# A change to a kernel

A Trainium2 kernel in Tile. Each change is traced through the code before it is run; then its result is given, and at the end why.

## The inputs

From the reference program:

~~~python
D_MODEL = 1024
BATCH = 1
SEQ = 128
DEPTH = 4
DEC_BATCH = 1
DEC_SEQ = 1024
PAST_LEN = 128
GRID_W = 64
N_MIXERS = 3
N_CONV_LAYERS = (DEPTH + 2) // 3
N_NA_LAYERS = (DEPTH + 1) // 3
N_SSD_LAYERS = DEPTH // 3
RMS_EPS = 1e-6
LN_EPS = 1e-5
CONF_WIDTH = D_MODEL
CONF_K = 31
NA_HEADS = 16
NA_HEAD_DIM = D_MODEL // NA_HEADS
NA_WIDTH = NA_HEADS * NA_HEAD_DIM
NA_KH_MAX = 8
NA_KW = 16
NA_QB = 16
NA_KB = NA_QB + NA_KW
ATTN_BLOCK = 128
NEG_INF = -1e30
SSD_INNER = 2 * D_MODEL
SSD_HEAD_DIM = 64
SSD_HEADS = SSD_INNER // SSD_HEAD_DIM
SSD_STATE = 128
SSD_GROUPS = 4
SSD_GN = SSD_GROUPS * SSD_STATE
SSD_CONV = 7
SSD_CHUNK = 128
kernel_name = "hybrid_diffusion_trunk_step"
F32 = jnp.float32
~~~

The reference program's inputs, by name, type and shape:

~~~text
x_prompt: float32 [1, 128, 1024]
x_sample: float32 [1, 1024, 1024]
cache_k: float32 [1, 1, 128, 16, 64]
cache_v: float32 [1, 1, 128, 16, 64]
state_ssm: float32 [1, 1, 2, 32, 64, 128]
c: float32 [1, 1024]
c_ctx: float32 [1024]
ada_w: float32 [4, 1024, 3072]
ada_b: float32 [4, 3072]
norm_w: float32 [4, 1024]
final_norm_w: float32 [1024]
conv_w_in: float32 [2, 1024, 3072]
conv_b_in: float32 [2, 3072]
conv_w_dw: float32 [2, 31, 1024]
conv_b_dw: float32 [2, 1024]
conv_ln_w: float32 [2, 1024]
conv_ln_b: float32 [2, 1024]
conv_w_out: float32 [2, 1024, 1024]
conv_b_out: float32 [2, 1024]
na_w_in: float32 [1, 1024, 4096]
na_rpb: float32 [1, 16, 15, 31]
na_w_out: float32 [1, 1024, 1024]
ssd_w_in: float32 [1, 1024, 5184]
ssd_w_conv: float32 [1, 7, 3072]
ssd_b_conv: float32 [1, 3072]
ssd_a_log: float32 [1, 2, 32]
ssd_dt_bias: float32 [1, 2, 32]
ssd_d: float32 [1, 32]
ssd_norm_w: float32 [1, 2048]
ssd_w_out: float32 [1, 2048, 1024]
~~~

## The kernel

This version passes the check below. Parts that the changes do not touch are left out, as marked.

~~~python
from contextlib import ExitStack
from itertools import chain
import concourse.bass as bass
import concourse.tile as tile
from concourse import mybir
from concourse.masks import make_identity
from concourse._compat import with_exitstack
F32 = mybir.dt.float32
F32R = mybir.dt.float32r
I32 = mybir.dt.int32
U8 = mybir.dt.uint8
AF = mybir.ActivationFunctionType
ALU = mybir.AluOpType
AX = mybir.AxisListType
PSUM = bass.MemoryType.PSUM
DRAM = bass.MemoryType.DRAM
P = 128
D = 1024
KT = D // P
CTX = 128
LAT = 1024
T = CTX + LAT
BW = 384
NB = T // BW
DEPTH = 4
CONV_K = 31
CPAD = CONV_K // 2
ULEN = CPAD + CTX + CPAD + LAT + CPAD
CLEN = CTX + CPAD + LAT
RMS_EPS = 1e-6
LN_EPS = 1e-5
NEG = -1e30
POOL_TAPS = 10, 10
POOL_LAST = 10, 10
STEPS_A_UNIT = 4
GENS_A_UNIT = 3
TAIL0 = ([(), (), (0,), (1,), (2,), (3,), (4,), (5, 6)], (7,), 0, 10)
TAIL3 = ([(), (), (0,), (1,), (2,), (3,), (4,), (5, 6)], (7,), 1, 10)
NCH = T // P
SH = 32
NG = 4
SCONV = 7
SPAD = SCONV // 2
SULEN = SPAD + CTX + SPAD + LAT + SPAD
SCLEN = CTX + SPAD + LAT
Z_FILL = 6
ITS_A_UNIT = 0.75
ITS_MAX = 2
W_OUT = 0, 0, 1
GATE_A_UNIT = 4
OUT_SCAN = 4
GATE_DVE = 4
YO = 3
XSD = 1
Z_UNITS = [(m, 0) for m in range(2 * KT)]
Z_UNITS += [(m, b) for m in range(2 * KT) for b in (1, 2) if b == 1 or m < 2 * KT - Z_FILL]
Z_UNITS += [(m, 2) for m in range(2 * KT - Z_FILL, 2 * KT)]
LAG = 4
# ... lines 59 to 63 left out
VEC_AT = 5
SSD_ADA = [[(2 * m, 2 * m + 1) for m in range(KT)], [(16 + m,) for m in range(KT)], [()] * KT]
XBC_ORDER = list(range(16, 20)) + list(range(16)) + list(range(20, 24))
TAIL = {0: TAIL0, 3: TAIL3}
REST = 4
VECS = [("c", KT), ("c_ctx", KT), ("ada_b", 24 * DEPTH), ("norm_w", KT * DEPTH), ("conv_b_in", 48), ("conv_b_dw", 16),
# ... lines 70 to 72 left out
VAR_MM = 2
NA_FIRST = (0, 1), (2,), (3,)
NA_NEXT = (3,), (2,), (0, 1)
NA_LAST = (2,), (), (0, 1)
STEPS_P = 15
STEPS_L = 11
def segs(b):
    return [(0, CTX, 1), (CTX, BW, 0)] if b == 0 else [(0, BW, 0)]
# ... lines 81 to 93 left out
def tok(b, s0):
    return b * BW + s0
GR, GG, GC = 16, 8, 8
GROUPS = [(0, 2), (2, 5), (5, 8)]
ROWS = [(0, 4), (4, 10), (10, 16)]
def cols_of_rows(a, b):
    return a.rearrange("p (r j c) -> p j r c", r=GR, j=GG)[:, GROUPS[b][0]:GROUPS[b][1]]
def rows_of_cols(a, b):
    return a.rearrange("p (j r c) -> p r j c", r=GR, j=GG)[:, ROWS[b][0]:ROWS[b][1]]
def like(order, a, b):
    if order is cols_of_rows:
        return a.rearrange("p (j r c) -> p j r c", r=GR, c=GC)
    return a.rearrange("p (r j c) -> p r j c", j=GG, c=GC)
def interleave(a, na, b, nb):
    done = [False, False]
    i = k = 0
    while not all(done):
        if not done[0] and (done[1] or i * nb <= k * na):
            done[0] = next(a, StopIteration) is StopIteration
            i += 1
        else:
            done[1] = next(b, StopIteration) is StopIteration
            k += 1
def part(gen, n):
    for _ in range(n):
        if next(gen, StopIteration) is StopIteration:
            return
        yield
def run(steps):
    for s in steps:
        s()
        yield
def also(a, b, n=1):
    for _ in a:
        for _ in part(b, n):
            pass
        yield
class Kern:
    def __init__(self, ctx, tc, A, O, depth):
        self.tc, self.nc, self.A, self.O = tc, tc.nc, A, O
        nc = self.nc
        self.const = ctx.enter_context(tc.tile_pool(name="const", bufs=1))
        self.blkp = ctx.enter_context(tc.tile_pool(name="blk", bufs=9))
        self.wraw = ctx.enter_context(tc.tile_pool(name="wraw", bufs=3))
        self.wsp = ctx.enter_context(tc.tile_pool(name="wsp", bufs=2))
        self.work = ctx.enter_context(tc.tile_pool(name="work", bufs=2))
        self.dram = ctx.enter_context(tc.tile_pool(name="dram", bufs=1, space=DRAM))
        self.mmp = ctx.enter_context(tc.tile_pool(name="mm", bufs=3, space=PSUM))
        self.xs = [A["x"]] + [self.dram.tile([P, KT, T], F32, name=f"xs{i}") for i in range(1, DEPTH)]
# ... lines 143 to 149 left out
    def blk(self, name, dt=F32):
        return self.blkp.tile([P, KT, BW], dt, name=name, tag="blk")
    def wk(self, tag, width=BW):
        return self.work.tile([P, 512], F32, name=tag, tag=tag, bufs=2)[:, :width]
    def mm(self, name="mm"):
        return self.mmp.tile([P, 512], F32, name=name, tag="mm")
    def setup(self):
        nc, A, const = self.nc, self.A, self.const
        self.ident = const.tile([P, P], F32, name="ident")
        make_identity(nc, self.ident)
        self.ones = const.tile([P, P], F32, name="ones")
# ... lines 161 to 165 left out
        self.vec = const.tile([P, off], F32, name="vec")
        self.load(self.vec[:, :VEC0], A["vec"][:, :VEC0])
        self.load(self.x_blk(0), self.x_in(0))
        self.sc = const.tile([P, KT, 32], F32, name="sc")
# ... lines 170 to 173 left out
        self.sel = const.tile([P, 2], F32, name="sel")
        nc.vector.tensor_reduce(
            out=self.sel, in_=self.ident.rearrange("p (g c) -> p c g", c=32)[:, 0:2, :], axis=AX.X, op=ALU.add)
        self.mod = [const.tile([P, 3 * KT, 2], F32, name=f"mod{l}") for l in range(DEPTH)]
        self.amul = [const.tile([P, KT, 2], F32, name=f"amul{l}") for l in range(DEPTH)]
    def load(self, out, in_):
        self.tc.keep_in_program_order(self.nc.sync.dma_start(out=out, in_=in_))
    def v(self, nm, i):
        o = self.voff[nm] + i
        return self.vec[:, o:o + 1]
    def ada_tile(self, l, i):
# ... lines 185 to 192 left out
        sb = self.work.tile([P, P], F32, name="ada_sb", tag="ada_sb", bufs=2)
        nc.scalar.copy(out=sb, in_=ps[:, :P])
        def end():
            self.ada_end = lambda: None
            ps2 = self.mm("ada_ps2")
            nc.tensor.matmul(ps2[:, 0:2], lhsT=sb, rhs=self.sel, start=True, stop=True)
            nc.vector.tensor_scalar(out=self.mod[l][:, i, :], in0=ps2[:, 0:2], scalar1=self.v("ada_b", l * 24 + i),
                                    scalar2=None, op0=ALU.add)
            if KT <= i < 2 * KT:
                nc.vector.tensor_scalar(out=self.amul[l][:, i - KT, :], in0=self.mod[l][:, i, :], scalar1=1.0,
                                        scalar2=self.v("norm_w", l * KT + i - KT), op0=ALU.add, op1=ALU.mult)
        self.ada_end = end
        self.defer(1, lambda: self.ada_end())
    def ada_gen(self, l, i0=0, i1=24):
        if l < self.depth:
            for i in range(i0, i1):
                self.ada_tile(l, i)
                yield
    def ada(self, l, i0, i1):
        for _ in self.ada_gen(l, i0, i1):
            pass
    def x_in(self, b):
        return self.xs[0][:, :, b * BW:(b + 1) * BW]
    def x_blk(self, b):
        self.xb.append(self.blk(f"x{b}"))
        return self.xb[b]
    def x_sums(self, b):
        self.acc.append(self.accp(b))
        for k in range(KT):
            self.sumsq(self.acc[b], self.xb[b][:, k, :], k)
    def accp(self, b):
        return self.work.tile([P, BW], F32, name=f"ssq{b}", tag="ssq", bufs=3)
    def sumsq(self, acc, x, k):
        nc = self.nc
        if k == 0:
            nc.scalar.activation(out=acc, in_=x, func=AF.Square)
        else:
            sq = self.wk("sq")
            nc.scalar.activation(out=sq, in_=x, func=AF.Square)
            nc.gpsimd.tensor_tensor(out=acc, in0=acc, in1=sq, op=ALU.add)
    def rstd(self, acc, n, eps, times=1.0):
        nc = self.nc
        ps = self.mm("st_ps")
        for j in range(3):
            nc.tensor.matmul(ps[:, j:j + 1], lhsT=acc[:, j * P:(j + 1) * P], rhs=self.ones[:, 0:1], start=True,
                             stop=True)
        return (yield from self.spread(self.rsqrt(ps[:, 0:3], n, eps), times))
    def rstd_row(self, row, n, eps):
        nc = self.nc
        ps = self.mm("st_ps")
        s = self.work.tile([P, BW], F32, name="row", tag="dg", bufs=1)
        nc.scalar.copy(out=s[0:1, :], in_=row[0:1, :])
        for j in range(3):
            nc.tensor.matmul(ps[:, j:j + 1], lhsT=s[0:1, j * P:(j + 1) * P], rhs=self.ones[0:1, 0:1], start=True,
                             stop=True)
        return (yield from self.spread(self.rsqrt(ps[:, 0:3], n, eps)))
    def rsqrt(self, x, n, eps):
        v = self.nc.vector
        t = lambda name: self.work.tile([P, 3], F32, name=name, tag=name, bufs=2)
# ... lines 252 to 262 left out
    def spread(self, y, times=1.0):
# ... lines 264 to 266 left out
        dg = self.work.tile([P, BW], F32, name="dg", tag="dg", bufs=1)
# ... lines 268 to 272 left out
        r = self.work.tile([P, BW], F32, name="rstd", tag="rstd", bufs=2)
# ... lines 274 to 332 left out
    def wload(self, i, pool=None):
        if i < len(self.specs) and i not in self.raws:
            src, width = self.specs[i]
            if pool:
                raw = pool.tile([P, KT, P], F32, name="raw0", tag="raw0", bufs=RAW0)
            else:
                raw = self.wraw.tile([P, KT, P], F32, name="raw", tag="raw")
            width = width or P
            d = self.nc.sync.dma_start(out=raw[:, :, :width], in_=src[:, :, :width])
            if i < 2 * KT + 2:
                self.tc.keep_in_program_order(d)
            self.raws[i] = raw
    def wsplit(self, i):
        if i < len(self.specs) and i not in self.split:
            nc = self.nc
            self.wload(i)
            width, raw = self.specs[i][1], self.raws.pop(i)
            wh = self.wsp.tile([P, KT, P], F32R, name="wh", tag="wh")
            wl = self.wsp.tile([P, KT, P], F32R, name="wl", tag="wl")
            s = raw[:, :, :width]
            nc.scalar.copy(out=wh[:, :, :width], in_=s)
            self.w_eng.tensor_tensor(out=wl[:, :, :width], in0=s, in1=wh[:, :, :width].bitcast(F32),
                                     op=ALU.subtract)
            self.split[i] = wh, wl
    def ahead(self, i):
        for k in (1, 2):
            if i + k not in self.split:
                self.wload(i + k)
        for k in (1, 2):
            if i + k < len(self.specs) and self.specs[i + k][1]:
                self.wsplit(i + k)
                break
    def wtake(self):
        i = self.wi
        self.wi += 1
        assert self.specs[i][1]
        self.wsplit(i)
        self.ahead(i)
        return self.split.pop(i)
    def rtake(self):
        i = self.wi
        self.wi += 1
        assert not self.specs[i][1]
        self.wload(i)
        raw = self.raws.pop(i)
        if i >= 2 * KT:
            self.ahead(i)
        return raw
    def unit(self, out, w, h, width=P, first=True, last=True):
        nc = self.nc
        (wh, wl), (hh, hl) = w, h
        for k in range(KT):
            f, l = first and k == 0, last and k == KT - 1
            nc.tensor.matmul(out, lhsT=wh[:, k, :width], rhs=hh[:, k, :], start=f, stop=False)
            nc.tensor.matmul(out, lhsT=wh[:, k, :width], rhs=hl[:, k, :], start=False, stop=False)
            nc.tensor.matmul(out, lhsT=wl[:, k, :width], rhs=hh[:, k, :], start=False, stop=l)
        self.tick()
    def defer(self, n, fn):
        self.pend.append([n, fn])
# ... lines 392 to 410 left out
    def flush(self):
        while self.trickle:
            self.trickle.pop(0)()
        while self.steps:
            self.steps.pop(0)()
        while self.pend or self.gens:
            due, self.pend = self.pend, []
            for e in due:
                e[1]()
            while self.gens:
                self.advance()
    def advance(self):
        if self.gens and next(self.gens[0], StopIteration) is StopIteration:
            self.gens.pop(0)
    def hb(self, h, b):
        while h[b] is None and self.gens:
            self.advance()
        while h[b] is None:
            self.pend.pop(0)[1]()
            while h[b] is None and self.gens:
                self.advance()
        return h[b]
    def out_begin(self, l, bias=None, pool=None):
# ... lines 434 to 437 left out
        if bias is not None:
            self.gb = self.work.tile([P, KT, 2], F32, name="gb", tag="gb", bufs=1)
# ... lines 440 to 443 left out
        if self.fin:
            self.fwp = pool
            self.fw = pool.tile([P, D], F32, name="fw", bufs=1)
            nc.scalar.dma_start(out=self.fw, in_=self.A["final_norm_w"].unsqueeze(0).broadcast_to([P, D]))
    def out_unit(self, l, m, b, w, g, xm, x0, order=None, stream=False):
# ... lines 449 to 465 left out
        xo = self.fwp.tile([P, BW], F32, name="fx", tag="fx", bufs=3) if self.fin else xm if stream else self.xb[b][:, m, :]
# ... lines 467 to 477 left out
    def out_proj(self, l, g, bias=None, order=None):
        nc = self.nc
        with self.tc.tile_pool(name="xm", bufs=2, reuse_waits="tile") as pool:
            self.out_begin(l, bias, pool)
            for grp in ((0, 1), (2,)):
                x0, x1 = (grp[0] * BW, (grp[-1] + 1) * BW) if order is None else (0, T)
                for ms in [(0, 1)] + [(m,) for m in range(2, KT)]:
                    w, xm = {}, {}
                    for m in ms:
                        w[m] = self.wtake()
                        xm[m] = pool.tile([P, x1 - x0], F32, name="xm", tag="xm", bufs=2)
# ... lines 489 to 496 left out
    def next_norm(self, l, b, x=None):
        h, x, a = self.h, x or self.xb[b], self.acc[b]
        if self.fin:
            self.defer(2, lambda: self.final_end(b, x, a))
        else:
            self.defer(1, lambda: self.gens.append(self.norm(l + 1, b, x, a, h)))
    def conv_layer(self, l, j, order):
        nc, tc, h = self.nc, self.tc, self.h
        with tc.tile_pool(name="cp", bufs=1, space=PSUM, reuse_waits="tile") as cp, ExitStack() as stack:
            cw = stack.enter_context(tc.tile_pool(name="cw", bufs=2, reuse_waits="tile"))
            close = stack.close
            up = [cw.tile([P, ULEN], F32, name=f"u{i}", bufs=1) for i in range(3)]
# ... lines 509 to 511 left out
            zd = self.dram.tile([P, KT, T], F32, name=f"zd{l}")
            def g_unit(m, b, w, sg):
                ps = self.mm("g_ps")
                self.unit(ps[:, :BW], w, self.hb(h, b))
                nc.scalar.activation(out=sg[:, b * BW:(b + 1) * BW], in_=ps[:, :BW], func=AF.Sigmoid,
                                     bias=self.v("conv_b_in", j * 24 + KT + m))
            def v_unit(m, b, w, sg, u):
                ps = self.mm("v_ps")
                self.unit(ps[:, :BW], w, self.hb(h, b))
                for s0, s1, c in segs(b):
                    o = tok(b, s0) + (CPAD if c else 2 * CPAD)
                    nc.vector.scalar_tensor_tensor(
                        out=u[:, o:o + s1 - s0], in0=ps[:, s0:s1], scalar=self.v("conv_b_in", j * 24 + m),
                        in1=sg[:, tok(b, s0):tok(b, s1)], op0=ALU.add, op1=ALU.mult)
            def z_tile(m):
                w = self.wtake()
                zt = cw.tile([P, T], F32, name="zt", tag="sg", bufs=2)
# ... lines 529 to 540 left out
            def sums(k, blocks):
                for b in blocks:
                    nc.tensor.matmul(s1[b][:, :BW], lhsT=self.ones, rhs=cb[b][:, k, :], start=(k == 0),
                                     stop=(k == KT - 1))
            tiles = conv_order(l)
            for t in tiles:
                m = t[-1]
                if t[0] == "g":
                    sg = cw.tile([P, T], F32, name="sg", tag="sg", bufs=2)
# ... lines 550 to 555 left out
                elif t[0] == "v":
# ... lines 557 to 565 left out
                    if m == 0:
                        cb += [self.blk(f"c{b}") for b in range(NB)]
                        s1 += [cp.tile([P, 512], F32, name="s1", tag="s1", bufs=2) for _ in range(2)]
# ... lines 569 to 591 left out
            with tc.tile_pool(name="lz", bufs=3, reuse_waits="tile") as self.lz:
# ... lines 593 to 596 left out
    def conv_norm(self, cp, b, j, c, s1, sums, zd, g):
        nc = self.nc
        if b == VAR_MM:
            self.var = cp.tile([P, 3 * 512], F32, name="var", tag="ca", bufs=1)
        if b < 2:
            sums(KT - 1, (b,))
        else:
            s1.append(cp.tile([P, 512], F32, name="s1", tag="s1", bufs=2))
            for k in range(KT):
                sums(k, (b,))
        mu = self.work.tile([P, BW], F32, name="mu", tag="rstd", bufs=2)
# ... lines 608 to 618 left out
        for k in range(KT):
            z = self.lz.tile([P, BW], F32, name="zk", tag="zk", bufs=3)
# ... lines 621 to 630 left out
    def dwconv(self, cw, cp, u, cb, j, m, order, split=False):
        nc = self.nc
        wt = lambda t: self.v("conv_w_dw", (j * CONV_K + t) * KT + m)
        ca = cp.tile([P, 3 * 512], F32, name="ca", tag="ca", bufs=1)[:, :CLEN]
        pa = cw.tile([P, CLEN], F32, name="pa", tag="pa", bufs=1)
        np_ = (POOL_LAST if m == KT - 1 else POOL_TAPS)[j]
        nd = CONV_K - np_
        def views(b):
            if b is None:
                return [lambda a: a]
            if order is None:
                return [lambda a: a[:, tok(b, 0) + (CPAD if b else 0):tok(b, BW) + CPAD]]
            lat = lambda a: a[:, CTX + CPAD:].rearrange("p (r x) -> p r x", r=GR)[
                :, :, GROUPS[b][0] * GC:GROUPS[b][1] * GC]
            return ([] if b else [lambda a: a[:, :CTX]]) + [lat]
        def pool(f, t):
            u_t, p = f(u[:, t:t + CLEN]), f(pa)
            if t == nd:
                nc.scalar.activation(out=p, in_=u_t, func=AF.Identity, scale=wt(t),
                                     bias=self.v("conv_b_dw", j * KT + m))
                return
            pt = f(cw.tile([P, CLEN], F32, name="pt", tag="pt", bufs=2))
            nc.scalar.activation(out=pt, in_=u_t, func=AF.Copy, scale=wt(t))
            nc.gpsimd.tensor_tensor(out=p, in0=p, in1=pt, op=ALU.add)
        def dve(f, t):
            u_t, c = f(u[:, t:t + CLEN]), f(ca)
            if t == 0:
                nc.vector.tensor_scalar(out=c, in0=u_t, scalar1=wt(t), scalar2=None, op0=ALU.mult)
            else:
                nc.vector.scalar_tensor_tensor(out=c, in0=u_t, scalar=wt(t), in1=c, op0=ALU.mult, op1=ALU.add)
        def end(b):
            for s0, s1, w in segs(b):
                i = slice(tok(b, s0) + (0 if w else CPAD), tok(b, s1) + (0 if w else CPAD))
                o, a0, a1 = cb[b][:, m, s0:s1], ca[:, i], pa[:, i]
                if order is not None and not w:
                    o = like(order, o, b)
                    a0, a1 = (order(a[:, CTX + CPAD:], b) for a in (ca, pa))
                nc.vector.tensor_tensor(out=o, in0=a0, in1=a1, op=ALU.add)
        def steps(b):
            out = []
            for i in range(nd):
                out += [lambda f=f, t=i: dve(f, t) for f in views(b)]
                for q in range(i * np_ // nd, (i + 1) * np_ // nd):
                    out += [lambda f=f, t=nd + q: pool(f, t) for f in views(b)]
            return out + [lambda c=c: end(c) for c in (range(NB) if b is None else (b,))]
        return [steps(b) for b in (range(NB) if split else (None,))]
    def na_layer(self, l, j):
        nc, tc, h = self.nc, self.tc, self.h
        with tc.tile_pool(name="nw", bufs=2, reuse_waits="tile") as nw, \
                tc.tile_pool(name="np", bufs=2, space=PSUM, reuse_waits="tile") as npp:
# ... lines 681 to 684 left out
            ck = self.wraw.tile([P, KT, P], F32, name="ck", tag="raw")
# ... lines 686 to 692 left out
            self.ks = nw.tile([P, 2, T], F32R, name="ks", tag="ks", bufs=1)
            self.qd = nw.tile([P, 2, T], F32R, name="qd", tag="qd", bufs=1)
            self.ql = nw.tile([P, T], F32R, name="ql", tag="ql", bufs=1)
            od = self.dram.tile([P, KT, T], F32, name=f"od{l}")
            g, og = [None] * NB, [None] * NB
            prev = None
            for p in range(KT):
                st = {}
                proj = self.na_proj(nw, p, l, j, st, prev)
                if prev is None:
# ... lines 703 to 705 left out
                    self.zero = self.bt[:, 2560:2560 + P]
                    nc.gpsimd.memset(self.zero, 0.0)
                    for n in range(3):
                        self.load_bias(0, n)
# ... lines 710 to 718 left out
    def na_tail(self, od, og, g):
        for b in range(NB):
            og[b] = self.blk(f"og{b}")
            g[b] = self.blk(f"gh{b}", F32R), self.blk(f"gl{b}", F32R)
            self.na_split(od, og, g, b, 0, KT - 1)
            yield
    def na_split(self, od, og, g, b, k0, k1):
        nc = self.nc
        nc.sync.dma_start(out=og[b][:, k0:k1, :], in_=od[:, k0:k1, b * BW:(b + 1) * BW])
        for k in range(k0, k1):
            self.split_to(g[b], k, og[b][:, k, :])
    def split_to(self, g, k, x):
        nc, (gh, gl) = self.nc, g
        nc.scalar.copy(out=gh[:, k, :], in_=x)
        (nc.vector if k == KT - 1 else nc.gpsimd).tensor_tensor(out=gl[:, k, :], in0=x, in1=gh[:, k, :].bitcast(F32),
                                                                op=ALU.subtract)
    def stack_keys(self, ps, ks, lo):
        nc = self.nc
        for hd, hs in enumerate((slice(0, 64), slice(64, 128))):
            nc.scalar.copy(out=ks[hs, hd], in_=ps[hs])
            nc.vector.tensor_tensor(out=lo[hs], in0=ps[hs], in1=ks[hs, hd].bitcast(F32), op=ALU.subtract)
        nc.sync.dma_start(out=ks[64:128, 0].bitcast(F32), in_=lo[0:64].bitcast(F32))
        nc.sync.dma_start(out=ks[0:64, 1].bitcast(F32), in_=lo[64:128].bitcast(F32))
    def stack_queries(self, ps, qd, ql):
        nc = self.nc
        for hd, hs in enumerate((slice(0, 64), slice(64, 128))):
            nc.scalar.mul(qd[hs, hd], ps[hs], 0.125)
            nc.vector.scalar_tensor_tensor(out=ql[hs], in0=ps[hs], scalar=0.125, in1=qd[hs, hd].bitcast(F32),
                                           op0=ALU.mult, op1=ALU.subtract)
        nc.sync.dma_start(out=qd[64:128, 0].bitcast(F32), in_=qd[0:64, 0].bitcast(F32))
        nc.sync.dma_start(out=qd[0:64, 1].bitcast(F32), in_=qd[64:128, 1].bitcast(F32))
    def load_bias(self, p, part):
        s0, s1 = ((0, 512), (512, 896), (896, 1280))[part]
        self.nc.sync.dma_start(out=self.bt[:, :2560].rearrange("p (h n) -> p h n", h=2)[:, :, s0:s1],
                               in_=self.A["na_bias"][0, p][:, :, s0:s1])
    def na_proj(self, nw, p, l, j, st, last):
        nc, h = self.nc, self.h
        zt = nw.tile([P, T], F32, name="zt", tag="zt", bufs=2)
        vk = nw.tile([P, T // P, P], F32, name="vk", tag="vk", bufs=2)
# ... lines 758 to 761 left out
        def unit(i, b, w):
# ... lines 763 to 773 left out
            elif i == 3:
                for s0, s1, c in segs(b):
# ... lines 776 to 778 left out
                    th = th2[b % 2][:, s0:s1]
                    nc.scalar.activation(out=th, in_=ps[:, s0:s1], func=AF.Tanh, scale=0.5)
                    nc.scalar.activation(out=th, in_=th, func=AF.Copy, scale=0.5, bias=0.5)
                    th = th if c else like(cols_of_rows, th, b)
                    nc.vector.tensor_tensor(out=o, in0=th, in1=a, op=ALU.mult)
# ... lines 784 to 787 left out
        def cache(n, t):
            nc.sync.dma_start(out=self.O[n][0, j, :, 2 * p:2 * p + 2, :].rearrange("t h d -> t (h d)"), in_=t)
        def turn_k():
            tp = self.mm("tr_ps")
            nc.tensor.transpose(tp[:, :P], kx, self.ident)
            nc.vector.tensor_copy(out=kc, in_=tp[:, :P])
            cache(2, kc)
        def tr(b, vt):
            tp = self.mm("tr_ps")
            for q in range(3):
                nc.tensor.transpose(tp[:, q * P:(q + 1) * P], vt[:, q * P:(q + 1) * P], self.ident)
            nc.vector.tensor_copy(out=vk[:, 3 * b:3 * b + 3, :],
                                  in_=tp[:, :BW].rearrange("p (q c) -> p q c", q=3))
            if b == 0:
                cache(3, vk[:, 0, :])
        def units(cols, order):
            w = {i: self.wtake() for i in cols}
            for b, i in order:
                while i < 2 and last and last["scored"] < min(3 * b + 2, GG - 1):
                    yield
                unit(i, b, w[i])
                yield
# ... lines 810 to 817 left out
    def na_attn(self, nw, npp, p, st, od, cv, cks):
# ... lines 819 to 824 left out
        for n, i in enumerate(tiles):
# ... lines 826 to 834 left out
            if i in (-1, 0, 4):
                ot, g0 = npp.tile([P, 512], F32, name="ot", tag="ot", bufs=1), i
            for m, jk in enumerate(wins):
                for hd in range(2):
                    hs = slice(64 * hd, 64 * hd + 64)
                    v = cv[:, p * P + 64 * hd:p * P + 64 * hd + 64] if jk is None else vk[:, jk, hs]
                    nc.tensor.matmul(ot[hs, (i - g0) * P:(i - g0 + 1) * P], lhsT=v,
                                     rhs=pts[hd][:, m * P:(m + 1) * P], start=(m == 0), stop=(m == len(wins) - 1))
            if i == -1:
# ... lines 844 to 850 left out
    def na_scores(self, nw, npp, p, i, st, cks):
        nc, qs = self.nc, slice((i + 1) * P, (i + 2) * P)
        s_ps = [npp.tile([P, 512], F32, name="s_ps", tag="s", bufs=2) for _ in range(2)]
# ... lines 854 to 865 left out
        for hd in range(2):
            for m, pt in enumerate(parts):
                nc.tensor.matmul(pt[hd][0], lhsT=self.qd[:, hd, qs], rhs=pt[hd][1], start=not m, stop=False)
        for hd, hs in enumerate((slice(0, 64), slice(64, 128))):
            for m, pt in enumerate(parts):
                nc.tensor.matmul(pt[hd][0], lhsT=self.ql[hs, qs], rhs=pt[hd][1][hs], start=False,
                                 stop=m == len(parts) - 1)
        st["scored"] = i
        out = []
        for hd in range(2):
            b = self.zero if o is None else self.bt[:, 1280 * hd + o:1280 * hd + o + n]
            sb = self.wk("nt", 512)
            mx = nw.tile([P, 1], F32, name="mx", tag="mx", bufs=4)
            nc.vector.tensor_tensor_reduce(out=sb[:, :n], in0=s_ps[hd][:, :n], in1=b, op0=ALU.add, op1=ALU.max,
                                           scale=1.0, scalar=-3e38, accum_out=mx)
            nm = nw.tile([P, 1], F32, name="nm", tag="nm", bufs=4)
# ... lines 882 to 886 left out
    def na_softmax(self, nw, sc):
        nc = self.nc
        sb, nm, n, wins = sc
        pr = self.wk("sq", 512)
        sm = nw.tile([P, 1], F32, name="sm", tag="sm", bufs=4)
        nc.scalar.activation(out=pr[:, :n], in_=sb[:, :n], func=AF.Exp, bias=nm, accum_out=sm)
        rc = nw.tile([P, 1], F32, name="rc", tag="rc", bufs=4)
        nc.vector.reciprocal(out=rc, in_=sm)
        nc.vector.tensor_scalar(out=pr[:, :n], in0=pr[:, :n], scalar1=rc, scalar2=None, op0=ALU.mult)
        return pr
    def na_transpose(self, nw, npp, hd, pr, n):
        nc = self.nc
        t_ps = npp.tile([P, 512], F32, name="t_ps", tag="t", bufs=2)
        for c in range(n // P):
            nc.tensor.transpose(t_ps[:, c * P:(c + 1) * P], pr[:, c * P:(c + 1) * P], self.ident)
        pt = nw.tile([P, 512], F32, name="pt", tag="pt", bufs=2)
        if hd:
            nc.vector.tensor_copy(out=pt[:, :n], in_=t_ps[:, :n])
        else:
            nc.scalar.copy(out=pt[:, :n], in_=t_ps[:, :n])
        return pt
    def ssd_layer(self, l, j):
        nc, tc = self.nc, self.tc
        dr = lambda name, shape: self.dram.tile(shape, F32, name=name)
        self.xtok, self.zch, self.bch = (dr("ssd_xtok", [NCH, P, NG, 640]), dr("ssd_zch", [P, 2 * KT, T]),
                                         dr("ssd_bch", [P, 2 * NG, T]))
        self.rows, self.hbs = dr("ssd_rows", [2, NCH, SH, P]), dr("ssd_hb", [NCH, P, NG, 512])
        with tc.tile_pool(name="ss", bufs=1, reuse_waits="tile") as ss:
            self.al, self.wst, self.cd, self.ea = (ss.tile([P, NCH, 2, SH], F32, name=n)
                                                   for n in ("al", "wst", "cd", "ea"))
            self.dtb = ss.tile([P, NCH, SH], F32, name="dtb")
            self.dsk = ss.tile([P, SH], F32, name="dsk")
            self.below = ss.tile([P, P], U8, name="below")
            with tc.tile_pool(name="s1", bufs=2, reuse_waits="tile") as s1, \
                    tc.tile_pool(name="s1p", bufs=1, space=PSUM, reuse_waits="tile") as s1p:
                self.ssd_xbc(s1, s1p, j, self.ssd_dt(s1, s1p, j))
# ... lines 923 to 925 left out
            with tc.tile_pool(name="s3", bufs=2, reuse_waits="tile") as s3, \
                    tc.tile_pool(name="s3p", bufs=2, space=PSUM, reuse_waits="tile") as s3p:
                misc = self.blk("misc").rearrange("p k c -> p (k c)")
                self.hf = misc[:, :2 * D].rearrange("p (g c) -> p g c", g=NG)
                for k in range(NG):
                    self.ssd_state0(s3.tile([P, 4, P], F32, name="st0", tag="yo", bufs=YO),
                                    s3p.tile([P, 512], F32, name="st0_ps", tag="st", bufs=2), j, 0, k, self.hf[:, k, :])
# ... lines 933 to 937 left out
                self.col = [s3.tile([P, 3], F32, name="col", tag="col", bufs=NB) for _ in range(NB)]
# ... lines 939 to 951 left out
                self.out_begin(l, pool=s3)
                self.w_eng = nc.gpsimd if W_OUT[0] else nc.vector
                for _ in gate:
                    pass
# ... lines 956 to 958 left out
                self.gens.append(gated(2))
                self.w_eng = nc.gpsimd if W_OUT[1] else nc.vector
                for _ in self.ssd_out(l, 1, g, s3):
                    pass
                for b in range(NB - 1):
                    self.next_norm(l, b, self.again(s3, l + 1, b))
                self.w_eng = nc.gpsimd if W_OUT[2] else nc.vector
                for _ in self.ssd_out(l, 2, g, s3):
                    pass
                self.next_norm(l, 2)
                self.w_eng = nc.gpsimd
    def again(self, pool, l, b):
        def load(k):
            x = pool.tile([P, BW], F32, name="xk", tag="xm", bufs=4)
            self.nc.sync.dma_start(out=x, in_=self.xs[l][:, k, b * BW:(b + 1) * BW])
            return x
        return load
    def ssd_out(self, l, b, g, pool):
        for m in range(KT):
            w = [self.wtake(), self.wtake()]
            xm = pool.tile([P, BW], F32, name="xm", tag="xm", bufs=4)
            self.nc.sync.dma_start(out=xm, in_=self.xs[l][:, m, b * BW:(b + 1) * BW])
            self.out_unit(l, m, b, w, self.hb(g, b), xm, b * BW, stream=(b < NB - 1))
            for i in SSD_ADA[b][m]:
                self.ada(l + 1, i, i + 1)
            yield
    def ssd_dt(self, s1, s1p, j):
        nc, A, h = self.nc, self.A, self.h
        N = NCH * 2 * SH
        db = s1.tile([2 * SH, 1], F32, name="db", bufs=1)
        nc.scalar.dma_start(out=db, in_=A["ssd_dt_bias"][j].rearrange("d (h o) -> (d h) o", o=1))
        aa = s1.tile([P, 2 * SH], F32, name="aa", bufs=1)
        nc.scalar.dma_start(out=aa, in_=A["ssd_a_log"][j].rearrange("d h -> (d h)").unsqueeze(0)
                            .broadcast_to([P, 2 * SH]))
        nc.scalar.activation(out=aa, in_=aa, func=AF.Exp)
        nc.vector.tensor_scalar(out=aa, in0=aa, scalar1=-1.0, scalar2=None, op0=ALU.mult)
        nc.scalar.dma_start(out=self.dsk, in_=A["ssd_d"][j].unsqueeze(0).broadcast_to([P, SH]))
        tri = []
        for i in range(2):
            t = s1.tile([P, P], F32, name=f"tri{i}", bufs=1)
            nc.gpsimd.affine_select(out=t, in_=self.ones, pattern=[[1 - 2 * i, P]], compare_op=ALU.is_ge, fill=0.0,
                                    base=0, channel_multiplier=2 * i - 1)
            tri.append(t)
        msk = s1.tile([P, P], F32, name="msk", bufs=1)
        nc.vector.tensor_tensor(out=msk, in0=self.ones, in1=tri[0], op=ALU.subtract)
        nc.vector.tensor_copy(out=self.below, in_=msk)
        tmp = self.blk("dtt").rearrange("p k c -> p (k c)")
        x, e, s, p, dt = (tmp[:, i * N:(i + 1) * N] for i in range(5))
        dr = self.blk("dtr").rearrange("p k c -> p (k c)")[:2 * SH, :T]
        w = self.wtake()
        for b in range(NB):
            ps = self.mm("dt_ps")
            self.unit(ps[:2 * SH, :BW], w, self.hb(h, b), 2 * SH)
            nc.scalar.activation(out=dr[:, b * BW:(b + 1) * BW], in_=ps[:2 * SH, :BW], func=AF.Identity, bias=db)
            yield
        for c0, n in ((0, 8), (8, 1)):
            ps = s1p.tile([P, 512], F32, name="dt_tp", tag="tp", bufs=2)
# ... lines 1016 to 1020 left out
        nc.vector.scalar_tensor_tensor(out=e, in0=x, scalar=-1.0, in1=x, op0=ALU.mult, op1=ALU.max)
        nc.scalar.activation(out=e, in_=e, func=AF.Exp, scale=-1.0)
        nc.vector.tensor_scalar(out=s, in0=e, scalar1=2.0, scalar2=None, op0=ALU.add)
        nc.vector.reciprocal(out=s, in_=s)
# ... lines 1025 to 1031 left out
        nc.vector.scalar_tensor_tensor(out=dt, in0=x, scalar=0.0, in1=p, op0=ALU.max, op1=ALU.add)
        v3 = lambda a: a.rearrange("p (c n) -> p c n", c=NCH)
        v4 = lambda a: a.rearrange("p (c d n) -> p c d n", c=NCH, d=2)
        da = e
        nc.vector.tensor_copy(out=self.dtb, in_=v4(dt)[:, :, 1, :])
        nc.vector.tensor_tensor(out=v3(da), in0=v3(dt), in1=aa.unsqueeze(1).broadcast_to([P, NCH, 2 * SH]),
                                op=ALU.mult)
        nc.vector.tensor_scalar(out=s, in0=dt, scalar1=1e-37, scalar2=None, op0=ALU.max)
        nc.scalar.activation(out=s, in_=s, func=AF.Ln)
        yield
        for d in range(2):
            dad = v4(da)[:, :, d, :]
            pa, pt = (s1p.tile([P, 512], F32, name=f"{q}_ps", tag="tp", bufs=2) for q in ("a", "tot"))
            n = NCH * SH
            nc.tensor.matmul(pa[:, :n], lhsT=tri[d], rhs=dad, start=True, stop=True)
            nc.tensor.matmul(pt[:, :n], lhsT=self.ones, rhs=dad, start=True, stop=True)
            pa3, pt3 = (a[:, :n].rearrange("p (c n) -> p c n", c=NCH) for a in (pa, pt))
            nc.vector.tensor_tensor(out=self.al[:, :, d, :], in0=pa3, in1=v4(s)[:, :, d, :], op=ALU.subtract)
            nc.scalar.activation(out=self.cd[:, :, d, :], in_=pt3, func=AF.Exp)
            nc.scalar.activation(out=self.ea[:, :, d, :], in_=pa3, func=AF.Exp)
            nc.vector.tensor_copy(out=v4(x)[:, :, d, :], in_=pt3)
            nc.vector.tensor_tensor(out=v4(x)[:, :, d, :], in0=v4(x)[:, :, d, :], in1=pa3, op=ALU.subtract)
        nc.scalar.activation(out=x, in_=x, func=AF.Exp)
        nc.vector.tensor_tensor(out=self.wst.rearrange("p c d n -> p (c d n)"), in0=x, in1=dt, op=ALU.mult)
        for c0 in range(0, NCH, 3):
            yield
            ps = s1p.tile([P, 512], F32, name="at_ps", tag="tp", bufs=2)
            for q in range(3):
                for d in range(2):
                    nc.tensor.matmul(ps[32 * d:32 * d + 32, q * P:(q + 1) * P], lhsT=v4(da)[:, c0 + q, d, :],
                                     rhs=tri[d], start=True, stop=True)
            at = s1.tile([2 * SH, 3, P], F32, name="at", tag="at", bufs=2)
            nc.vector.tensor_copy(out=at.rearrange("p q c -> p (q c)"), in_=ps[:2 * SH, :BW])
            for d in range(2):
                nc.scalar.dma_start(out=self.rows[d, c0:c0 + 3].rearrange("c h i -> h c i"),
                                    in_=at[32 * d:32 * d + 32])
    def ssd_xbc(self, s1, s1p, j, dt):
        nc, h = self.nc, self.h
        ub = [s1.tile([P, SULEN], F32, name=f"ub{i}", bufs=1) for i in range(2)]
        for u in ub:
            nc.gpsimd.memset(u, 0.0)
        def unit(b, w, u):
            ps = self.mm("x_ps")
            self.unit(ps[:, :BW], w, self.hb(h, b))
            for s0, s1_, c in segs(b):
                o = tok(b, s0) + (SPAD if c else 2 * SPAD)
                nc.scalar.copy(out=u[:, o:o + s1_ - s0], in_=ps[:, s0:s1_])
        def swish(m, ca):
            xo = s1.tile([P, T], F32, name="xo", tag="xo", bufs=2)
            for o0, o1, i0 in ((0, CTX, 0), (CTX, T, CTX + SPAD)):
                nc.scalar.activation(out=xo[:, o0:o1], in_=ca[:, i0:i0 + o1 - o0], func=AF.Silu,
                                     bias=self.v("ssd_b_conv", j * 24 + m))
            if m >= 16:
                nc.sync.dma_start(out=self.bch[:, m - 16, :], in_=xo)
            if m < 20:
                xt = s1.tile([P, NCH, P], F32, name="xtk", tag="xtk", bufs=1)
                for b in range(NB):
                    self.defer(1 + b, lambda b=b: turn(m, b, xo, xt))
        def turn(m, b, xo, xt):
            ps = s1p.tile([P, 512], F32, name="xt_ps", tag="tp", bufs=2)
            for q in range(3):
                nc.tensor.transpose(ps[:, q * P:(q + 1) * P], xo[:, (3 * b + q) * P:(3 * b + q + 1) * P], self.ident)
            nc.scalar.copy(out=xt[:, 3 * b:3 * b + 3, :], in_=ps[:, :BW].rearrange("p (q c) -> p q c", q=3))
            if b == NB - 1 and m % 4 == 3 and m < 16:
                self.defer(2, lambda: self.slow.append(back(m // 4)))
            if b == NB - 1:
                g, o = (m // 4, (m % 4) * P) if m < 16 else (m - 16, 512)
                nc.sync.dma_start(out=self.xtok[:, :, g, o:o + P].rearrange("c t n -> t c n"), in_=xt)
        def back(g):
            if g == 0:
                self.bk = [self.blk(f"bk{i}").rearrange("p k c -> p (k c)") for i in range(2)]
            yield from self.ssd_back(s1p, j, g)
        for n, m in enumerate(XBC_ORDER):
# ... lines 1105 to 1119 left out
            ca = s1p.tile([P, 3 * 512], F32, name="sca", tag="sca", bufs=1)[:, :SCLEN]
# ... lines 1121 to 1132 left out
    def ssd_z(self, j):
        nc, h = self.nc, self.h
        for n, (m, b) in enumerate(Z_UNITS):
            if not n or m != Z_UNITS[n - 1][0]:
                w = self.wtake()
            zt = self.wk("nt")
            ps = self.mm("sz_ps")
            self.unit(ps[:, :BW], w, self.hb(h, b))
            nc.scalar.activation(out=zt, in_=ps[:, :BW], func=AF.Tanh, scale=0.5)
            nc.vector.scalar_tensor_tensor(out=zt, in0=zt, scalar=1.0, in1=ps[:, :BW], op0=ALU.add, op1=ALU.mult)
            nc.sync.dma_start(out=self.zch[:, m, b * BW:(b + 1) * BW], in_=zt)
            yield
    def ssd_state0(self, st, ps, j, d, g, hs):
        nc = self.nc
        src = self.A["state_ssm"][0, j, d].rearrange("(k h) p n -> (h p) k n", h=2)
        nc.sync.dma_start(out=st, in_=src[:, 4 * g:4 * g + 4, :])
        for q in range(4):
            nc.tensor.transpose(ps[:, q * P:(q + 1) * P], st[:, q, :], self.ident)
        nc.vector.tensor_copy(out=hs, in_=ps)
    def xs_dt(self, eng, xs, xb, c, g, d):
        eng.tensor_tensor(out=xs.rearrange("p (h q) -> p h q", q=64),
                          in0=xb[:, 0:512].rearrange("p (h q) -> p h q", q=64),
                          in1=self.wst[:, c, d, 8 * g:8 * g + 8].unsqueeze(2).broadcast_to([P, 8, 64]), op=ALU.mult)
    def step_state(self, hs, g, c, d, st):
        nc = self.nc
        v = hs.rearrange("p (h q) -> p h q", q=64)
        nc.gpsimd.tensor_tensor(out=v, in0=v,
                                in1=self.cd[:, c, d, 8 * g:8 * g + 8].unsqueeze(2).broadcast_to([P, 8, 64]),
                                op=ALU.mult)
        nc.vector.tensor_tensor(out=hs, in0=hs, in1=st, op=ALU.add)
    def load_xb(self, xb, c, g):
        self.nc.sync.dma_start(out=xb, in_=self.xtok[c, :, g, :])
    def ssd_back(self, pp, j, g):
        nc = self.nc
        bk = self.bk
        xbs, xss = ([bk[0][:, o + i * n:o + i * n + n] for i in range(2)] for o, n in ((0, 640), (1280, 512)))
        hs, st = bk[0][:, 2304 + 0:2816], bk[1][:, 0:512].rearrange("p (q n) -> p q n", q=4)
        sos = [bk[1][:, 512 + i * 512:1024 + i * 512] for i in range(2)]
        ps = lambda: pp.tile([P, 512], F32, name="bk_ps", tag="tp", bufs=2)
        self.ssd_state0(st, ps(), j, 1, g, hs)
        for n, c in enumerate(range(NCH - 1, 0, -1)):
            nc.sync.dma_start(out=self.hbs[c, :, g, :], in_=hs)
            if c == 1:
                break
            xb, xs = xbs[n % 2], xss[n % 2]
            self.load_xb(xb, c, g)
            self.xs_dt(nc.gpsimd, xs, xb, c, g, 1)
            yield
            p = ps()
            nc.tensor.matmul(p, lhsT=xb[:, 512:640], rhs=xs, start=True, stop=True)
            self.step_state(hs, g, c, 1, p)
        xb = xbs[1]
        self.load_xb(xb, 0, g)
        for d in range(2):
            self.xs_dt(nc.gpsimd, xss[d], xb, 0, g, d)
        yield
        for d in range(2):
# ... lines 1190 to 1196 left out
    def ssd_scan(self, s3, s3p, its):
        nxt = self.ssd_decay(s3, s3p, *its[0], 0)
        for n, (c, g) in enumerate(its):
            cur = nxt
            if n + 1 < len(its):
                nxt = self.ssd_decay(s3, s3p, *its[n + 1], n + 1)
            self.ssd_y(s3, s3p, c, g, cur, self.tt[n % 2])
            yield
            if n % 12 == 11:
                self.ssd_sums(c // 3)
    def ssd_decay(self, s3, s3p, c, g, n):
        nc = self.nc
        cs, hs = slice(c * P, (c + 1) * P), slice(8 * g, 8 * g + 8)
        t = lambda name, shape, bufs: s3.tile(shape, F32, name=name, tag=name, bufs=bufs)
        v = lambda a: a.rearrange("p (h i) -> p h i", h=8)
        wide = lambda a, n: a.unsqueeze(2).broadcast_to([P, 8, n])
        xb = t("xbt", [P, 640], 2)
        self.load_xb(xb, c, g)
# ... lines 1215 to 1217 left out
        for d in range(2):
            nc.sync.dma_start(out=r[d], in_=self.rows[d, c, hs].rearrange("h i -> (h i)").unsqueeze(0)
                              .broadcast_to([P, D]))
        hb = None
        if c:
            hb = t("hb", [P, 512], 2)
            nc.sync.dma_start(out=hb, in_=self.hbs[c, :, g, :])
        sp = s3p.tile([P, 512], F32, name="sp", tag="s", bufs=1)
        nc.tensor.matmul(sp[:, :P], lhsT=bc[:, 0, :], rhs=bc[:, 1, :], start=True, stop=True)
        for d, eng in ((1, nc.gpsimd), (0, nc.vector)):
            eng.tensor_tensor(out=v(r[d]), in0=v(r[d]), in1=wide(self.al[:, c, d, hs], P), op=ALU.subtract)
        nc.vector.copy_predicated(v(r[0]), self.below.unsqueeze(1).broadcast_to([P, 8, P]), v(r[1]))
        nc.scalar.activation(out=r[0], in_=r[0], func=AF.Exp)
        junk = t("junk", [P, P], 1)
        sd = t("sd", [P, 1], 2)
        nc.vector.tensor_tensor_reduce(out=junk, in0=sp[:, :P], in1=self.ident, op0=ALU.mult, op1=ALU.add, scale=1.0,
                                       scalar=0.0, accum_out=sd)
        co = t("co", [P, 8], 2)
        nc.vector.scalar_tensor_tensor(out=co, in0=self.dtb[:, c, hs], scalar=sd, in1=self.dsk[:, hs], op0=ALU.mult,
                                       op1=ALU.add)
        xd = t("xd", [P, 512], 1)
        nc.gpsimd.tensor_tensor(out=xd.rearrange("p (h q) -> p h q", q=64),
                                in0=xb[:, 0:512].rearrange("p (h q) -> p h q", q=64), in1=wide(co, 64), op=ALU.mult)
        m = v(r[0])
        nc.vector.tensor_tensor(out=m, in0=m, in1=sp[:, :P].unsqueeze(1).broadcast_to([P, 8, P]), op=ALU.mult)
        xs = None
        if 0 < c < NCH - 1:
            xs = t("xsd", [P, 512], XSD)
            self.xs_dt(nc.vector, xs, xb, c, g, 0)
        return xb, hb, m, bc[:, 1, :], xd, xs
    def ssd_y(self, s3, s3p, c, g, cur, tt):
        nc = self.nc
        xb, hb, m, ct, xd, xs = cur
        y = s3p.tile([P, 512], F32, name="y_ps", tag="y", bufs=2)
        if c:
            for d, (hs, t) in enumerate(((self.hf[:, g, :], tt[0]), (hb, tt[1]))):
                ps = s3p.tile([P, 512], F32, name="g_ps", tag="st", bufs=2)
                nc.tensor.matmul(ps, lhsT=ct, rhs=hs, start=True, stop=True)
                nc.vector.tensor_tensor(
                    out=t.rearrange("p (h q) -> p h q", q=64), in0=ps.rearrange("p (h q) -> p h q", q=64),
                    in1=self.ea[:, c, d, 8 * g:8 * g + 8].unsqueeze(2).broadcast_to([P, 8, 64]), op=ALU.mult)
        def turn(a, first, last):
            for k in range(4):
                ks = slice(k * P, (k + 1) * P)
                nc.tensor.matmul(y[:, ks], lhsT=a[:, ks], rhs=self.ident, is_transpose=True, start=(first and k == 0),
                                 stop=(last and k == 3))
# ... lines 1264 to 1273 left out
        if xs is not None:
            ps = s3p.tile([P, 512], F32, name="sf_ps", tag="st", bufs=2)
            nc.tensor.matmul(ps, lhsT=xb[:, 512:640], rhs=xs, start=True, stop=True)
            self.step_state(self.hf[:, g, :], g, c, 0, ps)
        yo = s3.tile([P, 4, P], F32, name="yo", tag="yo", bufs=YO)
# ... lines 1279 to 1283 left out
        if not g and not i:
            self.sqs = s3.tile([P, 3, 512], F32, name="sqs", tag="sqs", bufs=1)
        acc, yo = self.sqs[:, i, :], yo.rearrange("p q c -> p (q c)")
        if not g:
            nc.scalar.activation(out=acc, in_=yo, func=AF.Square)
        else:
            sq = self.wk("sq", 512)
            nc.scalar.activation(out=sq, in_=yo, func=AF.Square)
            nc.gpsimd.tensor_tensor(out=acc, in0=acc, in1=sq, op=ALU.add)
    def ssd_sums(self, b):
        nc = self.nc
        ps = self.mm("sq_ps")
        for i in range(3):
            for q in range(4):
                nc.tensor.matmul(ps[:, i:i + 1], lhsT=self.sqs[:, i, q * P:(q + 1) * P], rhs=self.ones[:, 0:1],
                                 start=(q == 0), stop=(q == 3))
        nc.vector.tensor_copy(out=self.col[b], in_=ps[:, 0:3])
    def ssd_gated(self, pool, j, b, g):
# ... lines 1302 to 1305 left out
        for k in range(2 * KT):
# ... lines 1307 to 1309 left out
            y = pool.tile([P, BW], F32, name="pk", tag="xm", bufs=4)
# ... lines 1311 to 1313 left out
            nc.scalar.copy(out=gh, in_=y)
            (nc.vector if k % GATE_DVE == 1 else nc.gpsimd).tensor_tensor(out=gl, in0=y, in1=gh.bitcast(F32),
                                                                          op=ALU.subtract)
            yield
        g[b] = out
    def final_turn(self, m, b, x):
        nc = self.nc
        ps = self.mm("yps")
        for j in range(3):
            nc.tensor.transpose(ps[:, j * P:(j + 1) * P], x[:, j * P:(j + 1) * P], self.ident)
        y = self.xb[b].rearrange("p k c -> p (k c)").rearrange("p (j d) -> p j d", j=3)
        nc.vector.tensor_tensor(out=y[:, :, m * P:(m + 1) * P], in0=ps[:, :BW].rearrange("p (j c) -> p j c", j=3),
                                in1=self.fw[:, m * P:(m + 1) * P].unsqueeze(1).broadcast_to([P, 3, P]), op=ALU.mult)
# ... lines 1327 to 1344 left out
        def loads(a, b):
            for i in range(a, b):
                self.wload(i, pool if i < 2 * KT else None)
        def steps(b, n):
            for _ in part(norms[b], n):
                pass
        def load(i):
            loads(i, i + 1)
            if i == VEC_AT:
                self.load(self.vec[:, VEC0:], self.A["vec"][:, VEC0:])
            if i == X1_AT:
                self.load(self.x_blk(1), self.x_in(1))
            if i == W0_AT:
                self.wload(2 * KT)
            if i == 2 * KT - 1:
                self.wload(2 * KT + 1)
                self.load(self.x_blk(2), self.x_in(2))
        for i in range(RAW0):
            load(i)
        def turn(b):
            self.x_sums(b)
            norms.append(self.norm(0, b, self.xb[b], self.acc[b], self.h))
# ... lines 1367 to 1386 left out
    def run(self):
        with self.tc.tile_pool(name="xt", bufs=1, reuse_waits="tile") as pool:
# ... lines 1389 to 1400 left out
_INS = ['vec', 'x', 'cache_k', 'cache_v', 'state_ssm', 'ada_w', 'final_norm_w', 'conv_w_in', 'conv_w_out', 'na_w_in', 'na_bias',
        'na_w_out', 'ssd_w_in', 'ssd_a_log', 'ssd_dt_bias', 'ssd_d', 'ssd_w_out']
_OUTS = [((1, 128, 1024), 'float32'), ((1, 1024, 1024), 'float32'), ((1, 1, 128, 16, 64), 'float32'),
         ((1, 1, 128, 16, 64), 'float32'), ((1, 1, 2, 32, 64, 128), 'float32')]
@with_exitstack
def trunk_kernel(ctx: ExitStack, tc: tile.TileContext, A, O, depth=DEPTH):
    Kern(ctx, tc, A, O, depth).run()
# ... lines 1408 to 1427 left out
    def tiles(w, kt=KT):
        *lead, k, n = w.shape
        w = np.concatenate([w, np.zeros((*lead, k, -n % P), w.dtype)], axis=-1)
        w = w.reshape(*lead, k // (kt * P), kt, P, -1, P)
        return np.moveaxis(w, (-5, -2, -3, -4, -1), (-5, -4, -3, -2, -1))
# ... lines 1433 to 1440 left out
def kernel(**inputs):
# ... lines 1442 to 1448 left out
    for name in _INS:
        a = _np.ascontiguousarray(laid[name])
        arrays[f"in_{name}"] = a
        args[name] = nc.dram_tensor(f"in_{name}", a.shape, _mybir.dt.from_np(a.dtype), kind="ExternalInput").ap()
    outs = [nc.dram_tensor(f"out_{i}", shape, _mybir.dt.from_np(_np.dtype(dt)), kind="ExternalOutput").ap()
# ... lines 1454 to 1459 left out
~~~

## The check

Each version is built for the chip and then run in the instruction-level simulator with its race detector on. The run must end, and the outputs must be finite and agree with the reference within bounds. A version can fail by a data race, a semaphore race, a deadlock, NaN or inf, wrong values, a read of memory that it has not written, or a refusal by the build. The simulator fills memory that was never written with NaN and refuses most reads of bytes that still belong to an earlier tile. Tile gives a tile its slot at its first write; tiles of one tag take their slots in the order in which the code first writes them, while other ready work may be reordered; a deadlock over slots is found when the kernel is built.

## Change 1, to the kernel above

~~~diff
--- before.py
+++ after.py
@@ -912,8 +912,8 @@
                                          dr("ssd_bch", [P, 2 * NG, T]))
         self.rows, self.hbs = dr("ssd_rows", [2, NCH, SH, P]), dr("ssd_hb", [NCH, P, NG, 512])
         with tc.tile_pool(name="ss", bufs=1, reuse_waits="tile") as ss:
-            self.al, self.wst, self.cd, self.ea = (ss.tile([P, NCH, 2, SH], F32, name=n)
-                                                   for n in ("al", "wst", "cd", "ea"))
+            self.nal, self.wst, self.cd, self.ea = (ss.tile([P, NCH, 2, SH], F32, name=n)
+                                                   for n in ("nal", "wst", "cd", "ea"))
             self.dtb = ss.tile([P, NCH, SH], F32, name="dtb")
             self.dsk = ss.tile([P, SH], F32, name="dsk")
             self.below = ss.tile([P, P], U8, name="below")
@@ -1046,7 +1046,7 @@
             nc.tensor.matmul(pa[:, :n], lhsT=tri[d], rhs=dad, start=True, stop=True)
             nc.tensor.matmul(pt[:, :n], lhsT=self.ones, rhs=dad, start=True, stop=True)
             pa3, pt3 = (a[:, :n].rearrange("p (c n) -> p c n", c=NCH) for a in (pa, pt))
-            nc.vector.tensor_tensor(out=self.al[:, :, d, :], in0=pa3, in1=v4(s)[:, :, d, :], op=ALU.subtract)
+            nc.vector.tensor_tensor(out=self.nal[:, :, d, :], in0=v4(s)[:, :, d, :], in1=pa3, op=ALU.subtract)
             nc.scalar.activation(out=self.cd[:, :, d, :], in_=pt3, func=AF.Exp)
             nc.scalar.activation(out=self.ea[:, :, d, :], in_=pa3, func=AF.Exp)
             nc.vector.tensor_copy(out=v4(x)[:, :, d, :], in_=pt3)
@@ -1224,10 +1224,11 @@
             nc.sync.dma_start(out=hb, in_=self.hbs[c, :, g, :])
         sp = s3p.tile([P, 512], F32, name="sp", tag="s", bufs=1)
         nc.tensor.matmul(sp[:, :P], lhsT=bc[:, 0, :], rhs=bc[:, 1, :], start=True, stop=True)
-        for d, eng in ((1, nc.gpsimd), (0, nc.vector)):
-            eng.tensor_tensor(out=v(r[d]), in0=v(r[d]), in1=wide(self.al[:, c, d, hs], P), op=ALU.subtract)
+        for d in (1, 0):
+            for q in range(8):
+                e = r[d][:, q * P:(q + 1) * P]
+                nc.scalar.activation(out=e, in_=e, func=AF.Exp, bias=self.nal[:, c, d, 8 * g + q:8 * g + q + 1])
         nc.vector.copy_predicated(v(r[0]), self.below.unsqueeze(1).broadcast_to([P, 8, P]), v(r[1]))
-        nc.scalar.activation(out=r[0], in_=r[0], func=AF.Exp)
         junk = t("junk", [P, P], 1)
         sd = t("sd", [P, 1], 2)
         nc.vector.tensor_tensor_reduce(out=junk, in0=sp[:, :P], in1=self.ident, op0=ALU.mult, op1=ALU.add, scale=1.0,
~~~

### Trace

1. The diff, hunk by hunk.
 - Hunk 1 renames the pool "ss" tile `al` to `nal`. It keeps the shape `[P, NCH, 2, SH]` (9·2·32 = 576 floats, 2304 bytes a partition) and bufs=1.
 - Hunk 2, in `ssd_dt`, swaps the operands. `nal[:, :, d, :]` = `v4(s)` minus `pa3`, with `pa3` in a PSUM tile of tag "tp".
 - Hunk 3, in `ssd_decay`, removes one gpsimd subtract on `r[1]`, one vector subtract on `r[0]`, and the single `Exp` on `r[0]` after `copy_predicated`. It adds 16 scalar activations, over d = 1, 0 and q = 0..7. Each works in place on 128 columns of `r[d]` with a `[P, 1]` bias from `nal`. No tag, bank or explicit semaphore is added.

2. The rename. Every printed use of `self.al` is one of the three edited lines. `self.nal` is written for d = 0 and d = 1 over all c and all 32 heads in `ssd_dt`, which runs through `ssd_xbc(s1, s1p, j, self.ssd_dt(...))`, ahead of the "s3" pool. Lines 923 to 925, 1105 to 1119, 1190 to 1196 and 1215 to 1217 are not shown, so a hidden use of the old name cannot be excluded; no printed line shows one. The bytes read by the new bias are those written in hunk 2, under the same name.

3. Is the swapped subtract legal and of the right sign? It has one SBUF input (`s`) and one PSUM input (`pa3`). The Trainium skill's PSUM page permits a VectorE instruction one PSUM tensor input, and there is only one here. `s` holds ln(max(dt, 1e-37)), from the `AF.Ln` line before the loop. The old argument was row − (a − ln dt). The new one is row + (ln dt − a). These are equal, rounding apart.

4. Indices of the bias. The old operand was `wide(self.al[:, c, d, hs], P)` with `hs = slice(8 * g, 8 * g + 8)`, and `v` splits columns as h = 8 blocks of 128.
 - First trip, g=0, q=0: columns 0:128, head 0.
 - Middle, g=2, q=3: columns 384:512, head 19.
 - Last, g=3, q=7: columns 896:1024, head 31, bias slice 31:32 of 32.
 `r[d]` receives a `[P, D]` broadcast and D = 1024, so the last slice ends exactly at its end. The bias is fp32, `[P, 1]`, in SBUF, which ACTIVATE accepts; with the default scale it computes exp(x + bias).

5. Can two engines touch `r` unordered? The DMA writes `r[d]`, eight scalar instructions rewrite disjoint blocks, then `copy_predicated` reads `r[1]` and writes `r[0]`. Each of these is a tracked access on a pool tile, so Tile inserts the waits from the DMA and from ScalarE to VectorE. Each activation reads and writes its own 128 columns element by element, and its neighbour on ScalarE touches different columns. The removed gpsimd producer took its wait with it; the replacement is ScalarE's. The later VectorE multiply `m` by `sp[:, :P]` used to wait on the scalar `Exp` and now follows `copy_predicated` on VectorE, again a tracked dependency. No race appears.

6. Slots. First writes of xbt, hb, the two rows, sp, junk, sd, co, xd and xsd remain in the same written order. The new instructions write no tile first and read only their own columns of `r[d]` and `nal`, which lives through the layer. ScalarE waits only on the row loads and on `nal`, which was finished before; neither depends on a later scalar instruction. No cycle is created.

7. Which elements survive the selection? `tri[0]` has pattern `[[1, P]]` and channel multiplier −1, so it is 1 where i − p ≥ 0. `msk = ones - tri[0]` is 1 where i < p, and `below` is its U8 copy. Partition p is source token t and the column is target i. So `r[0]` keeps i ≥ t from direction 0 and takes i < t from direction 1. Selecting exponentials gives the same kept values as exponentiating the selection, provided the copy is a true select. `copy_predicated` overwrites rather than multiplying by a mask, so a discarded inf cannot become inf·0.

8. What are the discarded elements now? `aa` is −exp(a_log), so `da = dt·aa` is negative. `pa` with `tri[0]` is a running sum that falls with position.
 - At d = 0, t = 127, i = 0, the argument is a(0) − a(127) + ln dt(127): the positive total of dt·|A| over 127 tokens, plus ln dt.
 - At i = t, the argument is just ln dt, which is harmless.
 - At a middle point, t = 64, i = 0, the argument is about half the full total.
 - Direction 1 mirrors this, with the growing side at i > t, discarded by the mask.
 Before the change, these arguments stayed ordinary finite numbers and were overwritten before `Exp`. Now `Exp` is applied to all of them.

9. Can the argument pass 88.7, where fp32 exp becomes inf? `setup_inputs` is not shown. With |A| = 1 and dt = softplus(0) = 0.693, the 127 steps give 88.0 and ln dt subtracts 0.37, which lands at 87.6, on the very edge. With |A| = 16 and dt = 0.1, the total is 203 and ln dt is −2.3, giving about 201, far above. With |A| = 1 and dt = 0.01 it stays near 1.3 − 4.6. There are 32 heads, 2 directions and 9 chunks, so one head of larger decay suffices. Overflow on the unused triangle is likely for usual state-space parameters, but the printed lines do not fix it.

10. Does such an inf reach an output? Step 7 says no: `r[1]` is read only through the predicate, and the inf in `r[0]` at i < t is replaced. `m` then multiplies only selected values, each at most about dt. An inf would therefore exist in `r[0]` and `r[1]` after the activations, and be gone from `m`. The outputs stay finite and correct. Whether the simulator stops at a non-finite instruction result is not settled by the printed code; the failure class counts inf on the way.

11. Weighing. Naming, indices, operand legality, ordering and slots close. Kept values agree with the old ones within rounding. The one open place is the added in-place `Exp` before `copy_predicated`, which evaluates the growing triangle and probably overflows for strongly decaying heads. If intermediates are checked, this is met at the first decay step with a large total. If only outputs are judged, the select line removes it and the version passes. The forecast leans slightly to inf on the way, with a pass as the close alternative.

Verdict before the run: it produces NaN or inf (chance of passing: 43 in 100).

### Result

The version produced NaN or inf.

~~~text
NonfiniteError: dt.float32@rw1_17079_set+128:[[3072, 128], [1, 128]]_acted has 3852 nonfinite elements, 23.5107421875%
~~~

## Trying a fix

Step 9 found the overflow. In the message, `rw1` at +128 fits `r[1]`, `q` = 1 (its allocation is likely in a left-out line): 3852 of 128·128 results, 23.51%, are nonfinite at the ACTIVATE. A repair must lower the unused triangle before `Exp`, in both directions.

~~~diff
--- before.py
+++ after.py
@@ -1226,4 +1226,6 @@
         nc.tensor.matmul(sp[:, :P], lhsT=bc[:, 0, :], rhs=bc[:, 1, :], start=True, stop=True)
         for d in (1, 0):
+            nc.gpsimd.affine_select(out=v(r[d]), in_=v(r[d]), pattern=[[0, 8], [1 - 2 * d, P]],
+                                    compare_op=ALU.is_ge, fill=NEG, base=0, channel_multiplier=2 * d - 1)
             for q in range(8):
                 e = r[d][:, q * P:(q + 1) * P]
~~~

The select uses the signs of `tri[d]`: direction 0 keeps i ≥ t, direction 1 keeps i ≤ t. Kept arguments are at most ln dt; the rest become about -1e30, whose `Exp` is 0. All elements taken by `copy_predicated` survive, and the biased `Exp` stays. No tile or slot is added. The new risk is the in-place `affine_select` with a two-part pattern and step 0, a form not printed elsewhere; it weighs little. Chance of passing: 87 in 100.

The patched version passed the check.

The patched version passed, not run on a chip. The patch cures the fault for the check: the growing side is filled before `Exp`, so no inf arises there. It gives up the row path without Pool: two `affine_select` calls replace the one gpsimd subtract. The reading of `rw1` as `r[1]` rests on left-out lines: the row pitch of 3072 is that of a `blk` tile, and the 1 may count the direction or the trip `n`, so the message does not fix the direction. Step 9 held the overflow likely; it was the run that found it. "must lower the unused triangle before `Exp`" is too strong; selecting before `Exp`, as the first kernel did, also avoids the overflow.

## Why change 1 failed

The rule is fp32 range together with the run: the simulator objects to a nonfinite result of an ACTIVATE, even one that is discarded later. Before the change the select stood ahead of the single `Exp`, so `Exp` saw only decaying arguments, and the growing side of `r[1]` never reached it. By the code, `copy_predicated` keeps inf out of `m`, so a chip should give the right values; that is not run.

On a chip. Only the checker objects to this; by the code and the pages no harm to the result on a chip follows (not run).

The trace in hindsight. The forecast was right, and by the real cause. Steps 8 and 9 decided it. Step 10 left open whether an inf that never reaches `m` is objected to; the message settles that it is. The sums of step 9 hold.

One wording of step 8 is off: it says of the discarded arguments that they "were overwritten before `Exp`". That holds for `r[0]`; those of `r[1]` were not overwritten, and simply never reached `Exp`.

Step 9 guessed decay values because `setup_inputs` is not shown; the result settles that the argument does overflow in at least one block of 128 columns, whose direction the printed lines do not fix. Steps 2 and 6 leaned on left-out lines, those of `ssd_decay` among them, for names and slots, and the patched version passed with them as they are.

To carry over. When an `Exp` is moved ahead of a mask or select, work out the exponent's sign and size on the discarded side, since this simulator rejects an inf even where the select would throw it away.
